# Transformer block with dilated attention, gated convolution and product-key expert layer

A Trainium2 kernel in Tile, and a series of changes to it. Each change is traced through the code, then its result is given.

The kernel streams 368 weight blocks through four `raw` slots, and `split_next` cuts each block into a high and a low F32R half held in three `whi` and three `wlo` slots, so that `mm3` forms each product from three matmuls. While the projections run on TensorE, `Flow` steps generators for the attention units and other side work, and the `Banks` counters ration PSUM banks and shared tiles among them. The expert layer fills `act` with gated activations over the `B_U` blocks and then accumulates the `B_VT` blocks into the two `vacc` tiles for the 256 prompt rows. The 32 sample rows go through `sparse`, which gathers expert rows by index and sums them in `accS`. Tile orders the engines through the tiles that they share, and a final scaling by the row norm writes `y`.

## The inputs

The reference program's inputs, by name, type and shape:

~~~text
x_prompt: float32 [1, 256, 1024]
x_sample: float32 [8, 4, 1024]
cache_kv_w128: float32 [1, 8, 128, 2, 8, 64]
cache_kv_w512: float32 [1, 8, 512, 2, 8, 64]
cache_kv_w2048: float32 [1, 8, 1024, 2, 8, 64]
state_conv: float32 [1, 8, 2, 1024]
norm1_g: float32 [1, 1024]
w_in: float32 [1, 1024, 9728]
conv_w: float32 [1, 3, 1024]
w_out_a: float32 [1, 1024, 1024]
w_out_b: float32 [1, 512, 1024]
w_o: float32 [1, 1024, 1024]
norm2_g: float32 [1, 1024]
peer_wq: float32 [1, 1024, 2048]
peer_keys: float32 [1, 2, 8, 128, 128]
peer_u: float32 [1, 16384, 1024]
peer_v: float32 [1, 16384, 1024]
final_g: float32 [1024]
~~~

## The kernel

This version passes the check below. Parts that the changes do not touch are left out, as marked.

~~~python
from contextlib import ExitStack
import numpy as np
import concourse.bass as bass
import concourse.tile as tile
from concourse import bacc as _bacc
from concourse import mybir
from concourse.bass_utils import run_bass_kernel_spmd
F32 = mybir.dt.float32
F32R = mybir.dt.float32r
F16 = mybir.dt.float16
I32 = mybir.dt.int32
U32 = mybir.dt.uint32
AF = mybir.ActivationFunctionType
OP = mybir.AluOpType
AX = mybir.AxisListType
P = 128
D = 1024
NT = 288
NP = 256
NS = 32
KT = 8
SLOTS = 8
HD = 64
GROUPS = ((128, 1), (512, 4), (2048, 16))
PAST = 1024
EPS = 1e-6
HEADS = 8
TOPK = 16
NEXP = 16384
BIG = 1.0e30
CHUNK_G = (0, 1, 1, 1, 1, 2, 2)
SLOPES = [2.0 ** (-(s + 1)) for s in range(SLOTS)]
B_Q, B_K, B_V, B_CONV, B_AG, B_BG, B_WQ, B_U, B_VT = (
    0, 12, 24, 36, 60, 76, 96, 112, 240)
B_WO = 88
N_BLOCKS = 368
GT = 4
GSCALE = 16384.0
class Banks:
    def __init__(self, pool, tag, n, w=512):
        self.pool, self.tag, self.n, self.w, self.free, self.made, self.back = pool, tag, n, w, n, 0, 0
    def get(self):
        assert self.free > 0, self.tag
        self.free -= 1
        self.made += 1
        return self.pool.tile([P, self.w], F32, tag=self.tag, name=f"{self.tag}{self.made}", bufs=self.n)
    def put(self, n=1, later=False):
        if later:
            self.back += n
        else:
            self.free += n
    def tick(self):
        self.free += self.back
        self.back = 0
def emit(ctx, tc, a):
    nc = tc.nc
    V, S, T, G, SY = nc.vector, nc.scalar, nc.tensor, nc.gpsimd, nc.sync
    ctx.enter_context(tc.manual_schedule())
    cp = ctx.enter_context(tc.tile_pool(name="cp", bufs=1))
    wp = ctx.enter_context(tc.tile_pool(name="wp", bufs=1))
    ps = ctx.enter_context(tc.tile_pool(name="ps", bufs=1, space=bass.MemoryType.PSUM))
    acc = Banks(ps, "acc", 2)
    psb = ExitStack()
    bg = Banks(psb.enter_context(tc.tile_pool(name="psb", bufs=1, space=bass.MemoryType.PSUM)), "bg", 6)
    cst = cp.tile([P, 49], F32, name="cst")
    ident = cp.tile([P, P], F32, tag="id", name="ident")
    sum4, iota16, eps = cst[:, 0:32], cst[:, 32:48], cst[:, 48:49]
    g2T = cp.tile([P, KT], F32, name="g2T")
    p2 = ctx.enter_context(tc.tile_pool(name="p2", bufs=1))
    raws, halves = {}, {}
    loaded, split = [0], [0]
    RAW, SPLIT = 4, 3
    pool_lo = set(range(B_WQ + 5, B_U + 48, 2))
    def load_to(n):
        while loaded[0] < min(n, N_BLOCKS):
            i = loaded[0]
            raws[i] = wp.tile([P, D], F32, tag="raw", name=f"raw{i}", bufs=RAW)
            SY.dma_start(raws[i], a["wpack"][i])
            loaded[0] += 1
    def split_next():
        i = split[0]
        load_to(i + 1)
        hi = wp.tile([P, D], F32R, tag="whi", name=f"whi{i}", bufs=SPLIT)
        lo = wp.tile([P, D], F32R, tag="wlo", name=f"wlo{i}", bufs=SPLIT)
        raw = raws.pop(i)
        S.copy(hi, raw)
        (G if i in pool_lo else V).tensor_sub(lo, raw, hi.bitcast(F32))
        halves[i] = (hi, lo)
        split[0] += 1
        load_to(i + 1 + RAW)
    def split_ahead(b):
        while split[0] < N_BLOCKS and split[0] < b + SPLIT:
            split_next()
    def weights(b):
        split_ahead(b)
        return halves.pop(b)
    def mm3(out, w, x, first, last):
        (wh, wl), (xh, xl) = w, x
        T.matmul(out, wh, xh, start=first, stop=False)
        T.matmul(out, wh, xl, start=False, stop=False)
        T.matmul(out, wl, xh, start=False, stop=last)
    class Flow:
        def __init__(self):
            self.gens, self.pools = [], [bg]
        def add(self, g, every=1, after=0):
            self.gens.append([g, every, after, None])
        def step(self):
            for x in self.pools:
                x.tick()
            for e in list(self.gens):
                g, every, wait, need = e
                if wait > 0:
                    e[2] -= 1
                    continue
                if need and not need():
                    continue
                try:
                    e[3] = next(g)
                    e[2] = every - 1
                except StopIteration:
                    self.gens.remove(e)
        def drain(self):
            n = 0
            while self.gens:
                self.step()
                n += 1
                assert n < 10000, [(e[0].__name__, e[0].gi_frame.f_lineno, e[0].gi_frame.f_locals.get('s'), e[0].gi_frame.f_locals.get('st')) for e in self.gens] + [(x.tag, x.free) for x in self.pools]
            return n
    flow = Flow()
    def square_by(t, r, v):
        if t.shape[1] == 1:
            V.scalar_tensor_tensor(t, r, r, v, op0=OP.mult, op1=OP.mult)
        else:
            V.tensor_mul(t, r, r)
            V.tensor_mul(t, t, v)
    def rstd(pool, ss, name):
        w, n = ss.shape
        v, r, t = (pool.tile([P, n], F32, tag=f"rs_{c}", name=f"{name}_{c}", bufs=2)[:w] for c in "vrt")
        V.tensor_scalar(v, ss, 1.0 / D, EPS, op0=OP.mult, op1=OP.add)
        S.activation(t, ss, AF.Sqrt, bias=eps[:w], scale=1.0 / D)
        V.reciprocal(r, t)
        square_by(t, r, v)
        V.scalar_tensor_tensor(r, t, -3.0, r, op0=OP.add, op1=OP.mult)
        square_by(t, r, v)
        V.tensor_scalar(t, t, -12.0, 1.0 / 16.0, op0=OP.add, op1=OP.mult)
        V.tensor_mul(r, r, t)
        return r
# ... lines 148 to 153 left out
    ncopied = [0]
    def copy_some(n):
        for _ in range(n):
            if ncopied[0] < len(copies):
                g, b, r, step = copies[ncopied[0]]
                SY.dma_start(a[f"kvs{g}"][b, r:r + step, :], a[f"cache{g}"][b, 4 + r:4 + r + step, :])
                ncopied[0] += 1
    x2d = a["x2_spill"]
    px = ctx.enter_context(tc.tile_pool(name="px", bufs=1))
    bias = px.tile([P, KT * NT], F32, tag="x", name="bias")
    ca = ExitStack()
    pa = ca.enter_context(tc.tile_pool(name="pa", bufs=1, side="right"))
    if True:
        with ExitStack() as c1:
            hH = p2.tile([P, KT, NT], F32R, tag="hi", name="hH")
            xf = p2.tile([P, KT, NT], F32, tag="lo", name="xf")
            uxH = pa.tile([P, KT, NT], F32R, tag="hi", name="uxH")
            uxL = pa.tile([P, KT, NT], F32R, tag="lo", name="uxL")
            ss = cp.tile([P, 3], F32, name="n1s")
            p1 = c1.enter_context(tc.tile_pool(name="p1", bufs=1))
            qT = p1.tile([P, 12, NT], F32, tag="qk", name="qT", bufs=2)
            kT = p1.tile([P, 12, NT], F32, tag="qk", name="kT", bufs=2)
            vn = p1.tile([P, 2, 1536], F32, tag="vn", name="vn")
            vs = p1.tile([96, 512], F32, name="vs")
            oT = p1.tile([P, 4, NT], F32, tag="oT", name="oT")
            biasP, biasS = bias[:, 0:1152], bias[:, 1152:2240]
            convw = p1.tile([P, 8, 3], F32, name="convw")
            stT = p1.tile([P, 8, 8, 2], F32, name="stT")
            cvo = p1.tile([P, 8, 18], F32, name="cvo")
            ones = p1.tile([P, P], F32, name="ones")
            g1T = p1.tile([P, KT], F32, name="g1T")
# ... lines 185 to 188 left out
            for k in range(0, KT, 2):
                SY.dma_start(xf[:, k:k + 2, :], a["xT"][:, k:k + 2, :])
            G.dma_start(cst, a["consts"][:, 128:177])
            G.dma_start(ident, a["consts"][:, 0:128])
            load_to(RAW)
            S.activation(ss[:1, 0:1], ones[:1, 0:1], AF.Sqrt)
            heat = bg.get()
            for _ in range(20):
                T.matmul(heat[:, :P], ones, ones, start=True, stop=True)
            bg.put()
            split_next()
            for k in range(KT):
                S.activation(uxH[:, k, :], xf[:, k, :], AF.Copy, scale=g1T[:, k:k + 1])
                V.scalar_tensor_tensor(uxL[:, k, :], xf[:, k, :], g1T[:, k:k + 1], uxH[:, k, :].bitcast(F32),
                                       op0=OP.mult, op1=OP.subtract)
            V.memset(bias[:, 1152:1153], 0.0)
            split_next()
            split_next()
            G.dma_start(biasS, a["biasS"])
            G.dma_start(biasP, a["biasP"])
            G.dma_start(convw, a["conv_wT"])
            G.dma_start(g2T, a["g2T"])
            G.dma_start(stT.rearrange("p a b c -> p a (b c)"), a["stateT"])
            wk = c1.enter_context(tc.tile_pool(name="wk", bufs=2))
            sc_t = Banks(wk, "sc", 4)
            pt_t = Banks(wk, "pt", 2)
            flow.pools += [sc_t, pt_t]
            clk = [0]
            xin = [(uxH, uxL)]
            def proj(b, banks=acc):
                w = weights(b)
                xH, xL = xin[0]
                clk[0] = b
                o = banks.get()
                for k in range(KT):
                    if k == KT // 2:
                        flow.step()
                    s = slice(k * P, (k + 1) * P)
                    if b:
                        mm3(o[:, :NT], (w[0][:, s], w[1][:, s]), (xH[:, k, :], xL[:, k, :]), k == 0, k == KT - 1)
                        continue
                    T.matmul(o[:, :NT], w[0][:, s], xH[:, k, :], start=k == 0, stop=False)
                    T.matmul(o[:, :NT], w[0][:, s], xL[:, k, :], start=False, stop=False)
                for k in range(0 if b else KT):
                    s = slice(k * P, (k + 1) * P)
                    T.matmul(o[:, :NT], w[1][:, s], xH[:, k, :], start=False, stop=k == KT - 1)
                return o[:, :NT]
            kvt = {}
            kv_n = [0]
            KV = 2
            def kv_load(n):
                while kv_n[0] < min(n, 28):
                    i = kv_n[0]
                    st, ch = divmod(i % 14, 7)
                    if i < 14 and i % 4 >= 2:
                        kvt[i] = pa.tile([P, KT * NT], F32, tag=("hi", "lo")[i % 2], name=f"kv{i}")[:, :2048]
                    else:
                        kvt[i] = wk.tile([P, 2048], F32, tag="kv", name=f"kv{i}", bufs=KV)
                    G.dma_start(kvt[i], a["kc" if i < 14 else "vc"][st, ch])
                    kv_n[0] += 1
            def softmax(t, n, name):
                m = wk.tile([P, 1], F32, tag="sm_m", name=f"{name}_m", bufs=4)
                l = wk.tile([P, 1], F32, tag="sm_l", name=f"{name}_l", bufs=4)
                V.reduce_max(m, t[:, :n], axis=AX.X)
                V.tensor_scalar_mul(m, m, -0.125)
                yield
                S.activation(t[:, :n], t[:, :n], AF.Exp, bias=m, scale=0.125, accum_out=l)
                yield
                V.reciprocal(l, l)
                V.tensor_scalar_mul(t[:, :n], t[:, :n], l)
                yield
            def attn_prompt(t, pr):
                heads = (2 * pr, 2 * pr + 1)
                rows = (slice(0, 64), slice(64, 128))
                nk = t + 1
                nb, w = 3 * nk, nk * P
                n = nb * P
                off = 0 if t == 0 else 384
                yield lambda: bg.free >= (2 if vdone[0] else 3) and sc_t.free >= 2
                sc_t.free -= 2
                scs = [wk.tile([P, 992], F32, tag="sc", name=f"sc{t}_{heads[h]}", bufs=sc_t.n) for h in range(2)]
                for gs in (range(3),) if t == 0 else (range(2), range(2, 3)):
                    if gs.start:
                        yield lambda: bg.free >= (2 if vdone[0] else 3)
                    pb = [bg.get() for _ in range(2)]
                    for g in gs:
                        for h in range(2):
                            T.matmul(pb[h][:, (g - gs.start) * w:(g - gs.start + 1) * w],
                                     qT[rows[h], g * 4 + pr, t * P:(t + 1) * P], kT[rows[h], g * 4 + pr, 0:w],
                                     start=True, stop=True)
                    yield
                    c0, c1 = gs.start * w, gs.stop * w
                    for h in range(2):
                        V.scalar_tensor_tensor(scs[h][:, c0:c1], biasP[:, off + c0:off + c1], -8.0 * SLOPES[heads[h]],
                                               pb[h][:, :c1 - c0], op0=OP.mult, op1=OP.add)
                    bg.put(2, later=True)
                sm = [softmax(scs[h], n, f"pp{t}_{heads[h]}") for h in range(2)]
                while True:
                    if [next(x, 1) for x in sm] == [1, 1]:
                        break
                    yield
                o = None
                for j0 in range(0, nb, 3):
                    yield lambda: bg.free >= (3 if o is None else 2) and pt_t.free >= 1 and vdone[0]
                    pt_t.free -= 1
                    pt = wk.tile([P, 8, P], F32, tag="pt", name=f"pt{t}_{pr}_{j0}", bufs=pt_t.n)
                    tbs = []
                    for h in range(2):
                        tb = bg.get()
                        tbs.append(tb)
                        for j in range(3):
                            T.transpose(tb[:, j * P:(j + 1) * P], scs[h][:, (j0 + j) * P:(j0 + j + 1) * P], ident)
                    if o is None:
                        o = bg.get()
                    if j0 + 3 == nb:
                        sc_t.put(2, later=True)
                    yield
                    for h in range(2):
# ... lines 307 to 320 left out
            def sample_scores():
                for st in range(2):
                    qbd = []
                    for g in range(3):
                        qb = wk.tile([P, 4, 4, SLOTS, 4], F32, tag=f"qbd{g}", name=f"qbd{st}_{g}", bufs=1)
# ... lines 326 to 358 left out
            def sample_rest(st):
# ... lines 360 to 364 left out
                sc = wk.tile([P, 992], F32, tag="sc", name=f"scS{st}", bufs=sc_t.n)
# ... lines 366 to 375 left out
                pt = wk.tile([P, 8, P], F32, tag="pt", name=f"ptS{st}", bufs=pt_t.n)
                ptn = wk.tile([96, P], F32, tag="ptn", name=f"ptn{st}", bufs=2)
# ... lines 378 to 409 left out
                on = wk.tile([P, 992], F32, tag="sc", name=f"on{st}", bufs=sc_t.n)
# ... lines 411 to 429 left out
            diag = wk.tile([P, NT], F32, tag="t", name="diag", bufs=5)
            rrow = wk.tile([P, NT], F32, tag="t", name="rrow", bufs=5)
            ssum = wk.tile([P, NT], F32, tag="t", name="ssum", bufs=5)
            for k in range(KT):
                q = wk.tile([P, NT], F32, tag="t", name=f"sq{k}", bufs=5) if k else ssum
# ... lines 435 to 437 left out
            hL = p2.tile([P, KT, NT], F32R, tag="lo", name="hL")
            def normalise():
                for k in range(0, KT, 2):
                    ks = slice(k, k + 2)
                    x = wk.tile([P, 992], F32, tag="sc", name=f"xs{k}", bufs=sc_t.n)[:, :2 * NT]
                    x = x.rearrange("p (k c) -> p k c", k=2)
                    V.tensor_add(x, uxH[:, ks].bitcast(F32), uxL[:, ks].bitcast(F32))
                    yield
                    V.tensor_mul(x, x, rrow[:, None].broadcast_to([P, 2, NT]))
                    S.copy(hH[:, ks], x)
                    yield
                    V.tensor_sub(hL[:, ks], x, hH[:, ks].bitcast(F32))
                    yield
# ... lines 451 to 513 left out
            oH = p1.tile([P, 4, NT], F32R, name="oH")
            oL = p1.tile([P, 4, NT], F32R, name="oL")
            def split_o():
                yield lambda: punits[0] == 16
                S.copy(oH[:, :, :NP], oT[:, :, :NP])
                yield
                V.tensor_sub(oL[:, :, :NP], oT[:, :, :NP], oH[:, :, :NP].bitcast(F32))
                yield lambda: len(sdone) == 2
                S.copy(oH[:, :, NP:], oT[:, :, NP:])
                V.tensor_sub(oL[:, :, NP:], oT[:, :, NP:], oH[:, :, NP:].bitcast(F32))
            def prompt_all():
                units = [(0, s) for s in range(4)] + [(1, s) for s in range(4)]
                for u in units:
                    flow.add(attn_prompt(*u))
                    yield
                    yield
                    yield
                    yield
# ... lines 532 to 536 left out
            for g in range(3):
                vt = []
                for i in range(4):
# ... lines 540 to 542 left out
                    v = wk.tile([P, NT], F32, tag="t", name=f"vt{g}_{i}", bufs=5)
# ... lines 544 to 549 left out
            zH = pa.tile([P, KT, NT], F32R, tag="hi", name="zH")
            zL = pa.tile([P, KT, NT], F32R, tag="lo", name="zL")
            def conv(c):
                flow.step()
                cc = proj(B_CONV + 3 * c)
                cs = wk.tile([P, NT], F32, tag="t", name=f"cs{c}", bufs=5)
                S.copy(cs, cc)
                acc.put()
                flow.step()
                hh = proj(B_CONV + 3 * c + 1)
                ep = wk.tile([P, 2 + NP], F32, tag="ep", name=f"ep{c}", bufs=1)
                es = wk.tile([P, 8, 6], F32, tag="es", name=f"es{c}", bufs=1)
                V.memset(ep[:, 0:2], 0.0)
                V.tensor_copy(es[:, :, 0:2], stT[:, c])
                V.tensor_mul(ep[:, 2:], cs[:, :NP], hh[:, :NP])
                V.tensor_mul(es[:, :, 2:6], cs[:, NP:].rearrange("p (b t) -> p b t", b=8),
                             hh[:, NP:].rearrange("p (b t) -> p b t", b=8))
                acc.put()
                flow.step()
                bb = proj(B_CONV + 3 * c + 2)
                y = wk.tile([P, NT], F32, tag="t", name=f"cy{c}", bufs=5)
                yp, ysm = y[:, :NP], y[:, NP:].rearrange("p (b t) -> p b t", b=8)
                V.tensor_scalar_mul(yp, ep[:, 0:NP], convw[:, c, 0:1])
                V.tensor_scalar_mul(ysm, es[:, :, 0:4], convw[:, c, 0:1])
                for i in (1, 2):
                    V.scalar_tensor_tensor(yp, ep[:, i:i + NP], convw[:, c, i:i + 1], yp, op0=OP.mult, op1=OP.add)
                    V.scalar_tensor_tensor(ysm, es[:, :, i:i + 4], convw[:, c, i:i + 1], ysm, op0=OP.mult, op1=OP.add)
                V.tensor_copy(cvo[:, c, 0:2], ep[:, NP:NP + 2])
                V.tensor_copy(cvo[:, c, 2:18].rearrange("p (b t) -> p b t", b=8), es[:, :, 4:6])
                V.tensor_mul(y, y, bb)
                acc.put()
                S.copy(zH[:, c, :], y)
                V.tensor_sub(zL[:, c, :], y, zH[:, c, :].bitcast(F32))
            for c in range(8):
                conv(c)
                copy_some(1)
            S.dma_start(a["conv_out"], cvo)
            mix = p1.tile([P, KT, NT], F32, tag="mix", name="mix")
            def gate_a(c, e):
                V.scalar_tensor_tensor(mix[:, c, :], e, 1.0, mix[:, c, :], op0=OP.add, op1=OP.mult)
                yield
            for c in range(8):
                flow.step()
                w = weights(B_AG + 2 * c)
                clk[0] = B_AG + 2 * c
                o = acc.get()
                for k in range(KT):
                    if k == KT // 2:
                        flow.step()
                    s = slice(k * P, (k + 1) * P)
                    mm3(o[:, :NT], (w[0][:, s], w[1][:, s]), (zH[:, k, :], zL[:, k, :]), k == 0, k == KT - 1)
                S.activation(mix[:, c, :], o[:, :NT], AF.Copy, scale=0.5)
                acc.put()
                flow.step()
                gp = proj(B_AG + 2 * c + 1)
                e = wk.tile([P, NT], F32, tag="t", name=f"ga{c}", bufs=5)
                S.activation(e, gp, AF.Tanh, scale=0.5)
                acc.put()
                flow.add(gate_a(c, e))
                copy_some(c % 2)
            clk[0] = B_BG
            flow.drain()
            x2T = px.tile([P, KT, NT], F32, tag="x", name="x2T")
            G.dma_start(x2T, a["xT"])
            mixH = pa.tile([P, KT, NT], F32R, tag="hi", name="mixH")
            mixL = pa.tile([P, KT, NT], F32R, tag="lo", name="mixL")
            def gate_b(c, e, yb):
                V.scalar_tensor_tensor(e, e, 1.0, yb, op0=OP.add, op1=OP.mult)
                V.tensor_add(mix[:, c, :], mix[:, c, :], e)
                yield
                S.copy(mixH[:, c, :], mix[:, c, :])
                V.tensor_sub(mixL[:, c, :], mix[:, c, :], mixH[:, c, :].bitcast(F32))
            for c in range(0, 8, 2):
                flow.step()
                w = weights(B_BG + 3 * (c // 2))
                ybs = []
                for f in range(2):
                    o = acc.get()
                    for k in range(4):
                        s = slice(f * 512 + k * P, f * 512 + (k + 1) * P)
                        mm3(o[:, :NT], (w[0][:, s], w[1][:, s]), (oH[:, k, :], oL[:, k, :]), k == 0, k == 3)
                    yb = wk.tile([P, NT], F32, tag="t", name=f"yb{c}_{f}", bufs=5)
                    S.activation(yb, o[:, :NT], AF.Copy, scale=0.5)
                    acc.put()
                    ybs.append(yb)
                for f in range(2):
                    flow.step()
                    gp = proj(B_BG + 3 * (c // 2) + 1 + f)
                    e = wk.tile([P, NT], F32, tag="t", name=f"gb{c}_{f}", bufs=5)
                    S.activation(e, gp, AF.Tanh, scale=0.5)
                    acc.put()
                    flow.add(gate_b(c + f, e, ybs[f]))
            flow.step()
            w_first = weights(B_WO)
            flow.drain()
    psb.close()
    ps2 = ctx.enter_context(tc.tile_pool(name="ps2", bufs=1, space=bass.MemoryType.PSUM))
    bg = Banks(ps2, "bh", 2)
    wide = Banks(ps2, "wide", 2, 1024)
    kp = ctx.enter_context(tc.tile_pool(name="kp", bufs=1))
    h2rep = kp.tile([P, D], F32, name="h2rep")
    ct2 = ExitStack()
    pt2 = ct2.enter_context(tc.tile_pool(name="pt2", bufs=1))
    g2n = pt2.tile([P, D], F32, name="g2n")
    G.dma_start(g2n, a["g2n"])
    u2H = pt2.tile([P, KT, NT], F32R, name="u2H")
    u2L = pt2.tile([P, KT, NT], F32R, name="u2L")
    ssum = pt2.tile([P, NT], F32, name="ssum")
    ones = pt2.tile([P, P], F32, name="ones2")
    diag = pt2.tile([P, NP], F32, name="diag2")
    rrow = pt2.tile([P, NP], F32, name="rrow2")
    ss4 = pt2.tile([P, 4, NS], F32, name="ss4")
    xs4 = pt2.tile([P, KT, 4, NS], F32, name="xs4")
    x2 = [pt2.tile([P, D], F32, name=f"x2_{t}") for t in range(3)]
    uH = p2.tile([P, KT, NT], F32R, tag="hi", name="h2H")[:, :, :NP]
    uL = p2.tile([P, KT, NT], F32R, tag="lo", name="h2L")[:, :, :NP]
    V.memset(ones, 1.0)
    for c in range(8):
        w = weights(B_WO + c) if c else w_first
        o = acc.get()
        for k in range(KT):
            s = slice(k * P, (k + 1) * P)
            mm3(o[:, :NT], (w[0][:, s], w[1][:, s]), (mixH[:, k, :], mixL[:, k, :]), k == 0, k == KT - 1)
        V.tensor_add(x2T[:, c, :], x2T[:, c, :], o[:, :NT])
        acc.put()
        S.activation(u2H[:, c, :], x2T[:, c, :], AF.Copy, scale=g2T[:, c:c + 1])
        V.scalar_tensor_tensor(u2L[:, c, :], x2T[:, c, :], g2T[:, c:c + 1], u2H[:, c, :].bitcast(F32),
                               op0=OP.mult, op1=OP.subtract)
        q = pt2.tile([P, NT], F32, tag="sq2", name=f"sq2_{c}", bufs=2) if c else ssum
# ... lines 679 to 683 left out
    def norm2():
# ... lines 685 to 690 left out
        ss = pt2.tile([P, 3], F32, name="n2s")
# ... lines 692 to 703 left out
        for k in range(0, KT, 2):
            h = pt2.tile([P, 2, NP], F32, tag="h2t", name=f"h2t{k}", bufs=2)
# ... lines 706 to 725 left out
    eidx = kp.tile([P, 32], I32, name="eidx")
    gateS = kp.tile([P, 32], F32, name="gateS")
    idxT = kp.tile([P, NP // GT, 2, GT], F16, name="idxT")
    gaT = kp.tile([P, NP // GT, 2, GT], F16, name="gaT")
    iotaR = kp.tile([P, P, 2], F16, name="iotaR")
# ... lines 731 to 734 left out
    tk = ct.enter_context(tc.tile_pool(name="tk", bufs=1, side="right"))
    keys = tk.tile([P, 16, P], F32, name="keys")
    G.dma_start(keys, a["keysT"])
    qh = tk.tile([P, 16, NT], F32, name="qh")
    scores = [tk.tile([P, 16, P], F32, tag="s", name=f"s_p{t}", bufs=2) for t in range(2)]
    scored = [0]
    def topk(s, nh, name, outs, ready):
        v = tk.tile([P, 8, 2, TOPK], F32, tag="v", name=f"{name}_v", bufs=2)
        ix = tk.tile([P, 8, 2, TOPK], U32, tag="ix", name=f"{name}_ix", bufs=2)
        ixf = tk.tile([P, 8, 2, TOPK], F32, tag="ixf", name=f"{name}_ixf", bufs=1)
        def top16(rows, cost):
            for src, vv, ii in rows:
                V.max(vv[:, 0:8], src)
# ... lines 748 to 765 left out
        cand = tk.tile([P, 8, TOPK, TOPK], F32, tag="cand", name=f"{name}_c", bufs=1)
# ... lines 767 to 772 left out
        sv = tk.tile([P, 8, TOPK], F32, tag="sv", name=f"{name}_sv", bufs=1)
        pos = tk.tile([P, 8, TOPK], U32, tag="pos", name=f"{name}_pos", bufs=1)
# ... lines 775 to 777 left out
        pa_ = tk.tile([P, 2, 8, TOPK], U32, tag="pab", name=f"{name}_pab", bufs=1)
        pf = tk.tile([P, 2, 8, TOPK], F32, tag="pf", name=f"{name}_pf", bufs=1)
# ... lines 780 to 783 left out
        ex = tk.tile([P, 8, TOPK], F32, tag="ex", name=f"{name}_ex", bufs=1)
# ... lines 785 to 787 left out
        for f in range(2):
            for h0 in range(0, nh, 4):
                hn = min(nh, h0 + 4) - h0
                hs = slice(h0, h0 + hn)
                eq = tk.tile([P, 4, TOPK, TOPK], F32, tag="eq", name=f"{name}_eq{f}_{h0}", bufs=1)
# ... lines 793 to 800 left out
        l = tk.tile([P, 8], F32, tag="l", name=f"{name}_l", bufs=1)
# ... lines 802 to 806 left out
    def topk_all():
        for t in range(2):
            r = [tk.tile([P, 8, TOPK], F32, tag=f"r{i}", name=f"r{t}_{i}", bufs=1) for i in range(3)]
# ... lines 810 to 816 left out
            gs = tk.tile([P, P], F32, tag="gs", name=f"gs{t}", bufs=1)
# ... lines 818 to 823 left out
        s = tk.tile([P, 16, P], F32, tag="s", name="s_smp", bufs=2)
# ... lines 825 to 832 left out
        i1s = tk.tile([P, 2, TOPK], F32, name="i1s")
        i2s = tk.tile([P, 2, TOPK], F32, name="i2s")
# ... lines 835 to 840 left out
    def topk_some(x):
        budget[0] = min(budget[0], 1.0) + x
        while budget[0] > 0 and not done[0]:
            r = next(gen, 0)
            if r == 0:
                done[0] = True
            elif r is None:
                return
            else:
                budget[0] -= r
    def key_scores(j0):
        for t in range(2):
            b = bg.get()
            for j in range(4):
                T.matmul(b[:, j * P:(j + 1) * P], qh[:, j0 + j, t * P:(t + 1) * P], keys[:, j0 + j, :],
                         start=True, stop=True)
            S.activation(scores[t][:, j0:j0 + 4, :].rearrange("p a b -> p (a b)"), b, AF.Copy, scale=r2[0][:, t:t + 1])
            bg.put()
        scored[0] = j0 + 4
    for j in range(16):
        w = weights(B_WQ + j)
        o = acc.get()
        for k in range(KT):
            s = slice(k * P, (k + 1) * P)
            mm3(o[:, :NT], (w[0][:, s], w[1][:, s]), (u2H[:, k, :], u2L[:, k, :]), k == 0, k == KT - 1)
        S.copy(qh[:, j, :], o[:, :NT])
        acc.put()
        if j:
            next(n2, None)
        copy_some(j % 4 == 3)
        topk_some(1.9 if j >= 5 else 0.0)
        if j % 4 == 0 and j:
            key_scores(j - 4)
    held, gated = [0], [0]
    late = []
    def run_s(i):
        w = weights(B_U + i)
        o = acc.get()
        for k in range(KT):
            s = slice(k * P, (k + 1) * P)
            mm3(o[:, :NP], (w[0][:, s], w[1][:, s]), (uH[:, k, :NP], uL[:, k, :NP]), k == 0, k == KT - 1)
        g, dst = gated[0], act[i // 64][:, i % 64, :]
        if g:
            e = evs[:, i % 2, :]
            S.activation(e[:, :g], o[:, :g], AF.Gelu)
            late.append(lambda: V.tensor_mul(dst[:, :g], dst[:, :g], e[:, :g]))
        if g < NP:
            S.activation(dst[:, g:], o[:, g:NP], AF.Gelu)
        held[0] = i + 1
        acc.put()
    def place_new(u, full):
        tt = slice(u * 8, u * 8 + 8)
        f = full.rearrange("p (t i) -> p i t", t=8)
        for c in range(2):
            n = min(max(held[0] - 64 * c, 0), 64)
            if n < 64:
                S.activation(act[c][:, n:, tt], f[:, 64 * c + n:64 * c + 64, :], AF.Copy, scale=1.0 / GSCALE)
    def place_held(u, full):
        tt = slice(u * 8, u * 8 + 8)
        f = full.rearrange("p (t i) -> p i t", t=8)
        for c in range(2):
            n = min(max(held[0] - 64 * c, 0), 64)
            if n:
                sl = act[c][:, :n, tt]
                V.scalar_tensor_tensor(sl, f[:, 64 * c:64 * c + n, :], 1.0 / GSCALE, sl, op0=OP.mult, op1=OP.mult)
        wide.put()
        gated[0] = u * 8 + 8
    def gates():
        def hot(u):
            z = u % 3
            e = hots[:, 0:z + 2:z + 1].rearrange("p f (q i t) -> p f q i t", q=2, t=2)
            w = (hots[:, 6:8].rearrange("p a b -> p (a b)") if z == 2 else wgts[:, z]).rearrange(
                "p (f q i t) -> p f q i t", f=2, q=2, t=2)
            sh = [P, 2, 2, P, 2]
            V.tensor_tensor(e, iotaR[:, None, None].broadcast_to(sh),
                            idxT[:, u].rearrange("p f (q o t) -> p f q o t", o=1, t=2).broadcast_to(sh), op=OP.is_equal)
            V.tensor_tensor(w, e[:, 0:1].broadcast_to(sh),
                            gaT[:, u].rearrange("p f (q o t) -> p f q o t", o=1, t=2).broadcast_to(sh), op=OP.mult)
            return e, w
# ... lines 920 to 939 left out
    def gate_some(i):
        n = 3 + NP // GT
        while stepped[0] < min(n, (i - first[0]) * n / (124 - first[0])):
            assert next(gg, 1) is None
            stepped[0] += 1
# ... lines 945 to 948 left out
    pact0 = ctx.enter_context(tc.tile_pool(name="pact0", bufs=1))
    act[0] = pact0.tile([P, 64, NP], F32, name="act0")
    for i in range(128):
        if not done[0]:
            topk_some(1.6 if i % 2 else 2.4)
        elif gg is None:
            ct.close()
            pact1 = ra.enter_context(tc.tile_pool(name="pact1", bufs=1, side="right"))
            act[1] = pact1.tile([P, 64, NP], F32, name="act1")
            oh = coh.enter_context(tc.tile_pool(name="oh", bufs=1))
            wgts = oh.tile([P, 2, 1024], F16, name="wgts")
            hots = px.tile([P, 8, 512], F16, tag="x", name="hots")
# ... lines 961 to 983 left out
    p3 = ctx.enter_context(tc.tile_pool(name="p3", bufs=1))
    vacc = [wide.get() for _ in range(2)]
    wsp = {}
    aa = px.tile([P, 2, 2, 2 * NP], F32R, tag="x", name="aa")
    def split_w(i):
        if i >= P or i in wsp:
            return
        src = act[i // 64][:, i % 64:i % 64 + 2, :].rearrange("p a b -> p (a b)")
        ah, al = aa[:, i // 2 % 2, 0, :], aa[:, i // 2 % 2, 1, :]
        S.copy(ah, src)
        V.tensor_sub(al, src, ah.bitcast(F32))
        for j in range(2):
            wsp[i + j] = (ah[:, j * NP:(j + 1) * NP], al[:, j * NP:(j + 1) * NP])
    def run_v(i):
        wh, wl = weights(B_VT + i)
        ah, al = wsp.pop(i)
        for t in range(2):
            tt = slice(t * P, (t + 1) * P)
            for j, (x, w) in enumerate(((ah, wh), (ah, wl), (al, wh))):
                for n in range(2):
                    nn = slice(n * 512, (n + 1) * 512)
                    T.matmul(vacc[t][:, nn], x[:, tt], w[:, nn], start=i == 0 and j == 0, stop=i == 127 and j == 2)
    accS = p3.tile([P, D], F32, name="accS")
    G.memset(accS, 0.0)
    G.dma_start(accS[:NS, :], x2d[NP:NT, :])
    def sparse():
        prev = None
        for j in range(34):
            if j < 32:
                gt = p2.tile([P, 2 * D], F32, tag=("hi", "lo")[j % 2], name=f"gt{j}")
                G.indirect_dma_start(out=gt, out_offset=None, in_=a["uv"],
                                     in_offset=bass.IndirectOffsetOnAxis(ap=eidx[:, j:j + 1], axis=0))
            if prev is not None:
                pg, pj = prev
                dot = p3.tile([P, 1], F32, tag="dot", name=f"dot{pj}", bufs=2)
                V.scalar_tensor_tensor(pg[:, :D], pg[:, :D], 1.0, h2rep, op0=OP.mult, op1=OP.mult, accum_out=dot)
                yield
                S.activation(dot, dot, AF.Gelu)
                S.activation(dot, dot, AF.Copy, scale=gateS[:, pj:pj + 1])
                V.scalar_tensor_tensor(accS, pg[:, D:], dot, accS, op0=OP.mult, op1=OP.add)
            else:
                yield
            prev = (gt, j) if j < 32 else None
            yield
            if j == 32:
                break
    def finish(x, t):
        w = x.shape[0]
        ss = p3.tile([P, 1], F32, tag="fss0", name=f"fss{t}", bufs=2)[:w]
        S.activation(fin[:w, D:], x, AF.Square, accum_out=ss)
        r = rstd(p3, ss, f"fin{t}")
        V.scalar_tensor_tensor(x, x, r, fin[:w, :D], op0=OP.mult, op1=OP.mult)
        SY.dma_start(a["y"][t * P:t * P + w, :], x)
    sp = sparse()
    steps = lambda i: max(i - 2, 0) * 4 // 7
    V_END = 126
    split_w(0)
    for i in range(V_END):
        split_ahead(B_VT + i)
        if i % 2 == 0:
            split_w(i + 2)
        if steps(i) != steps(i + 1):
            next(sp, None)
        if i == 120:
            assert next(sp, 1) == 1
            fin = p2.tile([P, 2 * D], F32, tag="hi", name="fin")
            x2f = p2.tile([P, 2, D], F32, tag="lo", name="x2f")
            S.dma_start(fin[:, :D], a["gfin"])
            S.dma_start(x2f[:, 0, :], x2d[0:P, :])
            S.dma_start(x2f[:, 1, :], x2d[P:NP, :])
            assert ncopied[0] == len(copies)
        run_v(i)
        if i == 121:
            for n in range(2):
                b = bg.get()
                T.matmul(b[:NS, :], sum4, accS[:, n * 512:(n + 1) * 512], start=True, stop=True)
                V.tensor_copy(accS[:NS, n * 512:(n + 1) * 512], b[:NS, :])
                bg.put()
        if i == 123:
            finish(accS[:NS, :], 2)
    ws = [weights(B_VT + i) for i in (126, 127)]
    def run_tail(t, nn):
        tt = slice(t * P, (t + 1) * P)
        o = vacc[t][:, nn]
        for i in range(2):
            (ah, al), (wh, wl) = wsp[126 + i], ws[i]
            for j, (x, w) in enumerate(((ah, wh), (ah, wl), (al, wh))):
                T.matmul(o, x[:, tt], w[:, nn], start=False, stop=i == 1 and j == 2)
    def add_rows(t, nn):
        V.tensor_add(x2f[:, t, nn], x2f[:, t, nn], vacc[t][:, nn])
        ss = p3.tile([P, 1], F32, tag=f"fss{nn.start}", name=f"fss{t}_{nn.start}", bufs=2)
        S.activation(fin[:, D + nn.start:D + nn.stop], x2f[:, t, nn], AF.Square, accum_out=ss)
        return ss
    cuts = [slice(0, 512), slice(512, 1024)]
    for t in range(2):
        for nn in cuts:
            run_tail(t, nn)
    sums = [[], []]
    for nn in cuts:
        sums[0].append(add_rows(0, nn))
    sums[1].append(add_rows(1, cuts[0]))
    def row_scale(t):
        V.tensor_add(sums[t][0], sums[t][0], sums[t][1])
        return rstd(p3, sums[t][0], f"fin{t}")
    def write_rows(t, nn, r):
        V.scalar_tensor_tensor(x2f[:, t, nn], x2f[:, t, nn], r, fin[:, nn], op0=OP.mult, op1=OP.mult)
        SY.dma_start(a["y"][t * P:(t + 1) * P, nn], x2f[:, t, nn])
    r0 = row_scale(0)
    sums[1].append(add_rows(1, cuts[1]))
    write_rows(0, cuts[0], r0)
    r1 = row_scale(1)
    for t, n, r in ((0, 1, r0), (1, 0, r1), (1, 1, r1)):
        write_rows(t, cuts[n], r)
def host(inp):
    f = {k: np.ascontiguousarray(np.asarray(v)) for k, v in inp.items()}
    d = {}
    d["x_prompt"] = f["x_prompt"][0]
    d["x_sample"] = f["x_sample"].reshape(NS, D)
    def cols(w, k, tiles):
        return np.ascontiguousarray(w.reshape(k, P, tiles, P).transpose(2, 1, 0, 3)).reshape(tiles, P, k * P)
    win = cols(f["w_in"][0], KT, 76)
    conv = win[0:24].reshape(3, 8, P, D)[[1, 2, 0]].transpose(1, 0, 2, 3).reshape(24, P, D)
# ... lines 1106 to 1109 left out
    blocks = [win[24:60], conv, ag, bg, cols(f["peer_wq"][0], KT, 16),
              np.ascontiguousarray(f["peer_u"][0].reshape(P, P, KT, P).transpose(0, 3, 2, 1)).reshape(P, P, D),
              f["peer_v"][0].reshape(P, P, D)]
    wp = np.concatenate(blocks, 0)
    d["wpack"] = wp
    d["g1T"] = np.ascontiguousarray(f["norm1_g"].reshape(KT, P).T)
    d["g2T"] = np.ascontiguousarray(f["norm2_g"].reshape(KT, P).T)
    d["g2n"] = np.ascontiguousarray(np.broadcast_to(f["norm2_g"], (P, D)))
    x = np.concatenate([d["x_prompt"], d["x_sample"]], 0)
# ... lines 1119 to 1148 left out
    def dist_mask(dq, win, dil):
        ok = (dq >= 0) & (dq <= win) & (dq % dil == 0)
        return np.where(ok, dq.astype(np.float32), np.float32(BIG))
# ... lines 1152 to 1169 left out
OUTS = {"y": (NT, D), "kT_out": (P, 12, NT), "v_out": (NT, 1536), "conv_out": (P, 8, 18),
        "kvs0": (8, 124, D), "kvs1": (8, 508, D), "kvs2": (8, 1020, D)}
def build(d, extra=None):
    nc = _bacc.Bacc("TRN2", target_bir_lowering=False, num_devices=1)
    a = {k: nc.dram_tensor(k, v.shape, mybir.dt.from_np(v.dtype), kind="ExternalInput").ap() for k, v in d.items()}
    for k, s in {**OUTS, **(extra or {})}.items():
        a[k] = nc.dram_tensor(k, s, F32, kind="ExternalOutput").ap()
    a["x2_spill"] = nc.dram_tensor("x2_spill", (NT, D), F32, kind="Internal").ap()
    with tile.TileContext(nc) as tc, ExitStack() as ctx:
        emit(ctx, tc, a)
    return nc
# ... lines 1181 to 1201 left out
~~~

## The check

Each version is built for the chip and then run in the instruction-level simulator with its race detector on. The run must end, and the outputs must be finite and agree with the reference within bounds. A version can fail by a data race (a PSUM bank conflict among them), a semaphore race, a deadlock, NaN or inf, wrong values, a read of memory that it has not written, or a refusal by the build. The simulator fills memory that was never written with NaN and refuses most reads of bytes that still belong to an earlier tile. Tile gives a tile its slot at its first write; tiles of one tag take their slots in the order in which the code first writes them, while other ready work may be reordered; a deadlock over slots is found when the kernel is built.

## Change 1, to the kernel above

~~~diff
--- before.py
+++ after.py
@@ -65,7 +65,6 @@
     cst = cp.tile([P, 49], F32, name="cst")
     ident = cp.tile([P, P], F32, tag="id", name="ident")
     sum4, iota16, eps = cst[:, 0:32], cst[:, 32:48], cst[:, 48:49]
-    g2T = cp.tile([P, KT], F32, name="g2T")
     p2 = ctx.enter_context(tc.tile_pool(name="p2", bufs=1))
     raws, halves = {}, {}
     loaded, split = [0], [0]
@@ -207,7 +206,6 @@
             G.dma_start(biasS, a["biasS"])
             G.dma_start(biasP, a["biasP"])
             G.dma_start(convw, a["conv_wT"])
-            G.dma_start(g2T, a["g2T"])
             G.dma_start(stT.rearrange("p a b c -> p a (b c)"), a["stateT"])
             wk = c1.enter_context(tc.tile_pool(name="wk", bufs=2))
             sc_t = Banks(wk, "sc", 4)
@@ -264,24 +262,30 @@
                 nb, w = 3 * nk, nk * P
                 n = nb * P
                 off = 0 if t == 0 else 384
-                yield lambda: bg.free >= (2 if vdone[0] else 3) and sc_t.free >= 2
+                yield lambda: bg.free >= (nk + 1 if vdone[0] else nk + 2) and sc_t.free >= 2
                 sc_t.free -= 2
-                scs = [wk.tile([P, 992], F32, tag="sc", name=f"sc{t}_{heads[h]}", bufs=sc_t.n) for h in range(2)]
-                for gs in (range(3),) if t == 0 else (range(2), range(2, 3)):
-                    if gs.start:
-                        yield lambda: bg.free >= (2 if vdone[0] else 3)
-                    pb = [bg.get() for _ in range(2)]
-                    for g in gs:
-                        for h in range(2):
-                            T.matmul(pb[h][:, (g - gs.start) * w:(g - gs.start + 1) * w],
-                                     qT[rows[h], g * 4 + pr, t * P:(t + 1) * P], kT[rows[h], g * 4 + pr, 0:w],
-                                     start=True, stop=True)
-                    yield
-                    c0, c1 = gs.start * w, gs.stop * w
-                    for h in range(2):
-                        V.scalar_tensor_tensor(scs[h][:, c0:c1], biasP[:, off + c0:off + c1], -8.0 * SLOPES[heads[h]],
-                                               pb[h][:, :c1 - c0], op0=OP.mult, op1=OP.add)
-                    bg.put(2, later=True)
+                pb = [bg.get() for _ in range(nk + 1)]
+                if t == 0:
+                    spots = [(h, g, pb[h][:, g * w:(g + 1) * w]) for g in range(3) for h in range(2)]
+                else:
+                    spots = [(0, 2, pb[1][:, 0:w]), (1, 0, pb[2][:, 0:w]), (0, 0, pb[0][:, 0:w]),
+                             (1, 1, pb[2][:, w:2 * w]), (0, 1, pb[0][:, w:2 * w]), (1, 2, pb[1][:, w:2 * w])]
+                for h, g, dst in spots:
+                    T.matmul(dst, qT[rows[h], g * 4 + pr, t * P:(t + 1) * P], kT[rows[h], g * 4 + pr, 0:w],
+                             start=True, stop=True)
+                yield
+                scs = []
+                for h in range(2):
+                    sc = wk.tile([P, 992], F32, tag="sc", name=f"sc{t}_{heads[h]}", bufs=sc_t.n)
+                    n1 = n if t == 0 else 512
+                    V.scalar_tensor_tensor(sc[:, :n1], biasP[:, off:off + n1], -8.0 * SLOPES[heads[h]],
+                                           pb[h * nk][:, :n1], op0=OP.mult, op1=OP.add)
+                    if t:
+                        V.scalar_tensor_tensor(sc[:, 512:768], biasP[:, off + 512:off + 768],
+                                               -8.0 * SLOPES[heads[h]], pb[1][:, h * w:(h + 1) * w],
+                                               op0=OP.mult, op1=OP.add)
+                    scs.append(sc)
+                bg.put(nk + 1, later=True)
                 sm = [softmax(scs[h], n, f"pp{t}_{heads[h]}") for h in range(2)]
                 while True:
                     if [next(x, 1) for x in sm] == [1, 1]:
@@ -582,7 +586,7 @@
                 V.tensor_sub(zL[:, c, :], y, zH[:, c, :].bitcast(F32))
             for c in range(8):
                 conv(c)
-                copy_some(1)
+                copy_some(c % 2)
             S.dma_start(a["conv_out"], cvo)
             mix = p1.tile([P, KT, NT], F32, tag="mix", name="mix")
             def gate_a(c, e):
@@ -606,7 +610,6 @@
                 S.activation(e, gp, AF.Tanh, scale=0.5)
                 acc.put()
                 flow.add(gate_a(c, e))
-                copy_some(c % 2)
             clk[0] = B_BG
             flow.drain()
             x2T = px.tile([P, KT, NT], F32, tag="x", name="x2T")
@@ -640,6 +643,7 @@
                     acc.put()
                     flow.add(gate_b(c + f, e, ybs[f]))
             flow.step()
+            copy_some(6)
             w_first = weights(B_WO)
             flow.drain()
     psb.close()
@@ -650,6 +654,8 @@
     h2rep = kp.tile([P, D], F32, name="h2rep")
     ct2 = ExitStack()
     pt2 = ct2.enter_context(tc.tile_pool(name="pt2", bufs=1))
+    g2T = pt2.tile([P, KT], F32, name="g2T")
+    G.dma_start(g2T, a["g2T"])
     g2n = pt2.tile([P, D], F32, name="g2n")
     G.dma_start(g2n, a["g2n"])
     u2H = pt2.tile([P, KT, NT], F32R, name="u2H")
@@ -865,9 +871,8 @@
             mm3(o[:, :NT], (w[0][:, s], w[1][:, s]), (u2H[:, k, :], u2L[:, k, :]), k == 0, k == KT - 1)
         S.copy(qh[:, j, :], o[:, :NT])
         acc.put()
-        if j:
-            next(n2, None)
-        copy_some(j % 4 == 3)
+        next(n2, None)
+        copy_some(j % 3 == 0)
         topk_some(1.9 if j >= 5 else 0.0)
         if j % 4 == 0 and j:
             key_scores(j - 4)
~~~

The change lays out the prompt scores in `nk + 1` banks taken together, moves `g2T` into `pt2`, and reschedules the `copy_some` and `n2` steps. Two things are to be checked: whether each head's `scalar_tensor_tensor` reads from `pb` the blocks its matmuls wrote, the shared `pb[1]` included, and whether the `bg.free` guards can always be met so that `flow.drain` ends.

For `t == 1`, `nk` is 2 and `w` is 256. Groups 0 and 1 go to `pb[0]` for head 0 and `pb[2]` for head 1; group 2 of both goes to `pb[1]`, in columns 0 to 255 and 256 to 511. The reads `pb[h * nk][:, :n1]` and `pb[1][:, h * w:(h + 1) * w]` name those same blocks.

The guards ask for at most `nk + 2`, or 4, of the 6 `bg` banks. The score banks are taken together and returned by `bg.put(nk + 1, later=True)`, so no unit waits holding part of a set.

The writes to `pb[1]` decide. `rows[h]` is partitions 0-63 or 64-127, so the heads' matmuls use different row tiles. The first and sixth of `spots` write one bank over all 128 partitions. The Trainium skill's PSUM page says different row tiles may not access one bank at once and leaves the synchronising to software. All six matmuls are issued on PE without a yield, and no other engine touches `pb[1]` between them, so no semaphore wait orders the sixth after the first. They race.

Verdict: it fails with a data race.

Result: the version failed with a data race.

~~~text
PsumBankConflict: PSUM bank conflict (core 0): PE WRITE(bg45_2611) and the earlier PE WRITE(bg45_2611) both use PSUM bank 5, partitions 0-31, and nothing orders them: the earlier instruction is PE instruction #1643 and engine PE is only synchronized with PE instructions through #1620. PSUM collision: two Tensor Engine matmuls from different row tiles (stationary operands at SBUF partitions 0 and 64, tiling mode 64x128) write the same PSUM bank quadrant (partitions 0-127 and 0-127) without ordering. The PE array runs different row tiles of one tiling mode concurrently; on trn2 this is NRT error 1004 (PSUM_COLLISION) at 4 or more fp32 columns per matmul and silently wrong sums at 1-2 columns. Order the two with a semaphore wait, or put them on different banks. (neuron-cc's scheduler fences such pairs, in a pass concourse does not run; Tile serializes the accesses to each PSUM bank.)
[cut]
~~~

## Change 2, to the kernel above

This one passes the check and is taken as given; a later change starts from it.

~~~diff
--- before.py
+++ after.py
@@ -65,7 +65,6 @@
     cst = cp.tile([P, 49], F32, name="cst")
     ident = cp.tile([P, P], F32, tag="id", name="ident")
     sum4, iota16, eps = cst[:, 0:32], cst[:, 32:48], cst[:, 48:49]
-    g2T = cp.tile([P, KT], F32, name="g2T")
     p2 = ctx.enter_context(tc.tile_pool(name="p2", bufs=1))
     raws, halves = {}, {}
     loaded, split = [0], [0]
@@ -207,10 +206,9 @@
             G.dma_start(biasS, a["biasS"])
             G.dma_start(biasP, a["biasP"])
             G.dma_start(convw, a["conv_wT"])
-            G.dma_start(g2T, a["g2T"])
             G.dma_start(stT.rearrange("p a b c -> p a (b c)"), a["stateT"])
             wk = c1.enter_context(tc.tile_pool(name="wk", bufs=2))
-            sc_t = Banks(wk, "sc", 4)
+            sc_t = Banks(wk, "sc", 3)
             pt_t = Banks(wk, "pt", 2)
             flow.pools += [sc_t, pt_t]
             clk = [0]
@@ -582,7 +580,7 @@
                 V.tensor_sub(zL[:, c, :], y, zH[:, c, :].bitcast(F32))
             for c in range(8):
                 conv(c)
-                copy_some(1)
+                copy_some(c % 2)
             S.dma_start(a["conv_out"], cvo)
             mix = p1.tile([P, KT, NT], F32, tag="mix", name="mix")
             def gate_a(c, e):
@@ -606,7 +604,6 @@
                 S.activation(e, gp, AF.Tanh, scale=0.5)
                 acc.put()
                 flow.add(gate_a(c, e))
-                copy_some(c % 2)
             clk[0] = B_BG
             flow.drain()
             x2T = px.tile([P, KT, NT], F32, tag="x", name="x2T")
@@ -640,6 +637,7 @@
                     acc.put()
                     flow.add(gate_b(c + f, e, ybs[f]))
             flow.step()
+            copy_some(6)
             w_first = weights(B_WO)
             flow.drain()
     psb.close()
@@ -650,6 +648,8 @@
     h2rep = kp.tile([P, D], F32, name="h2rep")
     ct2 = ExitStack()
     pt2 = ct2.enter_context(tc.tile_pool(name="pt2", bufs=1))
+    g2T = pt2.tile([P, KT], F32, name="g2T")
+    G.dma_start(g2T, a["g2T"])
     g2n = pt2.tile([P, D], F32, name="g2n")
     G.dma_start(g2n, a["g2n"])
     u2H = pt2.tile([P, KT, NT], F32R, name="u2H")
@@ -865,9 +865,8 @@
             mm3(o[:, :NT], (w[0][:, s], w[1][:, s]), (u2H[:, k, :], u2L[:, k, :]), k == 0, k == KT - 1)
         S.copy(qh[:, j, :], o[:, :NT])
         acc.put()
-        if j:
-            next(n2, None)
-        copy_some(j % 4 == 3)
+        next(n2, None)
+        copy_some(j % 3 == 0)
         topk_some(1.9 if j >= 5 else 0.0)
         if j % 4 == 0 and j:
             key_scores(j - 4)
~~~

## Change 3, on top of change 2

~~~diff
--- before.py
+++ after.py
@@ -65,6 +65,7 @@
     cst = cp.tile([P, 49], F32, name="cst")
     ident = cp.tile([P, P], F32, tag="id", name="ident")
     sum4, iota16, eps = cst[:, 0:32], cst[:, 32:48], cst[:, 48:49]
+    g2T = cp.tile([P, KT], F32, name="g2T")
     p2 = ctx.enter_context(tc.tile_pool(name="p2", bufs=1))
     raws, halves = {}, {}
     loaded, split = [0], [0]
@@ -206,9 +207,10 @@
             G.dma_start(biasS, a["biasS"])
             G.dma_start(biasP, a["biasP"])
             G.dma_start(convw, a["conv_wT"])
+            G.dma_start(g2T, a["g2T"])
             G.dma_start(stT.rearrange("p a b c -> p a (b c)"), a["stateT"])
             wk = c1.enter_context(tc.tile_pool(name="wk", bufs=2))
-            sc_t = Banks(wk, "sc", 3)
+            sc_t = Banks(wk, "sc", 4)
             pt_t = Banks(wk, "pt", 2)
             flow.pools += [sc_t, pt_t]
             clk = [0]
@@ -580,7 +582,7 @@
                 V.tensor_sub(zL[:, c, :], y, zH[:, c, :].bitcast(F32))
             for c in range(8):
                 conv(c)
-                copy_some(c % 2)
+                copy_some(1)
             S.dma_start(a["conv_out"], cvo)
             mix = p1.tile([P, KT, NT], F32, tag="mix", name="mix")
             def gate_a(c, e):
@@ -604,6 +606,7 @@
                 S.activation(e, gp, AF.Tanh, scale=0.5)
                 acc.put()
                 flow.add(gate_a(c, e))
+                copy_some(c % 2)
             clk[0] = B_BG
             flow.drain()
             x2T = px.tile([P, KT, NT], F32, tag="x", name="x2T")
@@ -637,7 +640,6 @@
                     acc.put()
                     flow.add(gate_b(c + f, e, ybs[f]))
             flow.step()
-            copy_some(6)
             w_first = weights(B_WO)
             flow.drain()
     psb.close()
@@ -1035,7 +1037,7 @@
         SY.dma_start(a["y"][t * P:t * P + w, :], x)
     sp = sparse()
     steps = lambda i: max(i - 2, 0) * 4 // 7
-    V_END = 126
+    V_END = 125
     split_w(0)
     for i in range(V_END):
         split_ahead(B_VT + i)
@@ -1060,39 +1062,56 @@
                 bg.put()
         if i == 123:
             finish(accS[:NS, :], 2)
-    ws = [weights(B_VT + i) for i in (126, 127)]
-    def run_tail(t, nn):
-        tt = slice(t * P, (t + 1) * P)
-        o = vacc[t][:, nn]
-        for i in range(2):
-            (ah, al), (wh, wl) = wsp[126 + i], ws[i]
-            for j, (x, w) in enumerate(((ah, wh), (ah, wl), (al, wh))):
-                T.matmul(o, x[:, tt], w[:, nn], start=False, stop=i == 1 and j == 2)
-    def add_rows(t, nn):
+    last = range(V_END, P)
+    ws = {i: weights(B_VT + i) for i in last}
+    cuts = [slice(0, 512), slice(512, 1024)]
+    def run_tail(t, nn, i):
+        (ah, al), (wh, wl) = wsp[i], ws[i]
+        for j, (x, w) in enumerate(((ah, wh), (ah, wl), (al, wh))):
+            T.matmul(vacc[t][:, nn], x[:, t * P:(t + 1) * P], w[:, nn], start=False, stop=i == P - 1 and j == 2)
+    for i in last:
+        for nn in cuts:
+            run_tail(0, nn, i)
+    for nn in cuts:
+        for i in last:
+            run_tail(1, nn, i)
+    xg = [wp.tile([P, D], F32, tag="raw", name=f"xg{t}", bufs=RAW) for t in range(2)]
+    junk = wp.tile([P, D], F32, tag="raw", name="junk", bufs=RAW)
+    sums = [[p3.tile([P, 1], F32, name=f"fss{t}_{n}") for n in range(2)] for t in range(2)]
+    def add_rows(t, n):
+        nn = cuts[n]
         V.tensor_add(x2f[:, t, nn], x2f[:, t, nn], vacc[t][:, nn])
-        ss = p3.tile([P, 1], F32, tag=f"fss{nn.start}", name=f"fss{t}_{nn.start}", bufs=2)
-        S.activation(fin[:, D + nn.start:D + nn.stop], x2f[:, t, nn], AF.Square, accum_out=ss)
-        return ss
-    cuts = [slice(0, 512), slice(512, 1024)]
-    for t in range(2):
-        for nn in cuts:
-            run_tail(t, nn)
-    sums = [[], []]
-    for nn in cuts:
-        sums[0].append(add_rows(0, nn))
-    sums[1].append(add_rows(1, cuts[0]))
+        S.activation(junk[:, nn], x2f[:, t, nn], AF.Square, accum_out=sums[t][n])
+        V.tensor_mul(xg[t][:, nn], x2f[:, t, nn], fin[:, nn])
     def row_scale(t):
-        V.tensor_add(sums[t][0], sums[t][0], sums[t][1])
-        return rstd(p3, sums[t][0], f"fin{t}")
-    def write_rows(t, nn, r):
-        V.scalar_tensor_tensor(x2f[:, t, nn], x2f[:, t, nn], r, fin[:, nn], op0=OP.mult, op1=OP.mult)
-        SY.dma_start(a["y"][t * P:(t + 1) * P, nn], x2f[:, t, nn])
-    r0 = row_scale(0)
-    sums[1].append(add_rows(1, cuts[1]))
-    write_rows(0, cuts[0], r0)
-    r1 = row_scale(1)
-    for t, n, r in ((0, 1, r0), (1, 0, r1), (1, 1, r1)):
-        write_rows(t, cuts[n], r)
+        v, r, q = (p3.tile([P, 1], F32, name=f"frs{t}_{c}") for c in "vrq")
+        V.tensor_scalar(v, sums[t][0], 1.0 / D, EPS, op0=OP.mult, op1=OP.add)
+        V.scalar_tensor_tensor(v, sums[t][1], 1.0 / D, v, op0=OP.mult, op1=OP.add)
+        S.activation(q, v, AF.Sqrt)
+        V.reciprocal(r, q)
+        square_by(q, r, v)
+        V.scalar_tensor_tensor(r, q, -3.0, r, op0=OP.add, op1=OP.mult)
+        square_by(q, r, v)
+        V.tensor_scalar(q, q, -12.0, 1.0 / 16.0, op0=OP.add, op1=OP.mult)
+        V.tensor_mul(r, r, q)
+        return r
+    def write_rows(t, n, r, e, q):
+        x = xg[t][:, cuts[n]]
+        if e is S:
+            S.activation(x, x, AF.Copy, scale=r)
+        else:
+            V.tensor_scalar_mul(x, x, r)
+        q.dma_start(a["y"][t * P:(t + 1) * P, cuts[n]], x)
+    for n in range(2):
+        add_rows(0, n)
+    r = row_scale(0)
+    add_rows(1, 0)
+    write_rows(0, 0, r, S, SY)
+    write_rows(0, 1, r, S, SY)
+    add_rows(1, 1)
+    r = row_scale(1)
+    write_rows(1, 0, r, S, S)
+    write_rows(1, 1, r, V, SY)
 def host(inp):
     f = {k: np.ascontiguousarray(np.asarray(v)) for k, v in inp.items()}
     d = {}
~~~

The change restores four `sc` slots and the early `g2T` load, leaves three blocks to the tail, and rewrites the final row scaling with `xg` and `junk` in the `raw` tag. Two things are to be checked: whether `halves` and `aa` keep the operands of blocks 125 to 127 until `run_tail` reads them, and whether `raw` slots are free when `xg` and `junk` are first written.

On the last pass `split_ahead(B_VT + 124)` has split through block 126, and `run_v(124)` reads 124. `ws = {i: weights(B_VT + i) for i in last}` then splits 127 into the slots of 124; blocks 125, 126 and 127 fill the three of `SPLIT`, and no split follows. The last `split_w` is `split_w(126)`, which writes half 1 of `aa`, last read by `run_v(123)`; 124 and 125 stay in half 0. `run_v` covers 0 to 124, and `run_tail` covers 125 to 127 once for each `t` and `nn`, with `start=False`.

All 368 blocks are split before `xg` is made. The four `raw` slots hold blocks 364 to 367, whose only readers, `S.copy(hi, raw)` and the `tensor_sub`, are already issued. `xg` and `junk` need three slots, and for those slots their first writes in `add_rows` wait only on those readers.

`row_scale` adds both half sums times `1.0 / D` and `EPS`, and takes the two refinement steps of `rstd`. `xg` holds `x2f` times the gain, and `write_rows` multiplies by `r`, the same product as before.

Verdict: it passes the check.

Result: the version passed the check.

## Change 4, on top of change 3

~~~diff
--- before.py
+++ after.py
@@ -650,8 +650,6 @@
     h2rep = kp.tile([P, D], F32, name="h2rep")
     ct2 = ExitStack()
     pt2 = ct2.enter_context(tc.tile_pool(name="pt2", bufs=1))
-    g2T = pt2.tile([P, KT], F32, name="g2T")
-    G.dma_start(g2T, a["g2T"])
     g2n = pt2.tile([P, D], F32, name="g2n")
     G.dma_start(g2n, a["g2n"])
     u2H = pt2.tile([P, KT, NT], F32R, name="u2H")
@@ -867,8 +865,9 @@
             mm3(o[:, :NT], (w[0][:, s], w[1][:, s]), (u2H[:, k, :], u2L[:, k, :]), k == 0, k == KT - 1)
         S.copy(qh[:, j, :], o[:, :NT])
         acc.put()
-        next(n2, None)
-        copy_some(j % 3 == 0)
+        if j:
+            next(n2, None)
+        copy_some(j % 4 == 3)
         topk_some(1.9 if j >= 5 else 0.0)
         if j % 4 == 0 and j:
             key_scores(j - 4)
@@ -1053,6 +1052,9 @@
             S.dma_start(x2f[:, 0, :], x2d[0:P, :])
             S.dma_start(x2f[:, 1, :], x2d[P:NP, :])
             assert ncopied[0] == len(copies)
+            accH = fin[:, D:].bitcast(F32R)
+            S.copy(accH, accS)
+            V.tensor_sub(accS.bitcast(F32R), accS, fin[:, D:])
         run_v(i)
         if i == 121:
             for n in range(2):
~~~

The change drops the second `g2T`, restores the earlier `n2` and `copy_some` steps, and at `i == 120` splits `accS` into `accH`, held in `fin[:, D:]`, and a remainder written back to `accS`. Two things are to be checked: whether `fin[:, D:]` is free to hold `accH` at that point, and whether the `sum4` matmuls at `i == 121` sum the full value accumulated by `sparse`.

At `i == 120`, `assert next(sp, 1) == 1` requires `sparse` to have ended, so no later instruction uses a `gt` tile, and `fin` takes the `hi` slot. `S.dma_start(fin[:, :D], a["gfin"])` fills only the first 1024 columns. The other half is next written by the `AF.Square` activation in `finish` at `i == 123`, and `add_rows` writes `junk` instead. `fin[:, D:]` is therefore free, and `S.copy(accH, accS)` is ordered before the subtraction that reads it.

`V.tensor_sub(accS.bitcast(F32R), accS, fin[:, D:])` leaves in `accS` only the remainder, `accS` minus `accH`. At `i == 121` each half gets one matmul, `T.matmul(b[:NS, :], sum4, accS[:, n * 512:(n + 1) * 512], start=True, stop=True)`. No matmul takes `accH`; its one reader was the subtraction.

So `b` holds the sum of the remainders, and `V.tensor_copy` puts that into `accS[:NS]`. The sample rows loaded from `x2d[NP:NT, :]` and the 32 gathered terms of each partition were carried by `accH` and are lost. `finish(accS[:NS, :], 2)` then normalises the remainder, and rows 256 to 287 of `y` are wrong.

Verdict: it gives wrong values.

Result: the version gave wrong values.

~~~text
output 0 (1, 256, 1024): relative error 1.487e-06 (under 2e-2 is asked for); farthest at (0, 191, 464): -3.896616220474243 for -3.8965871334075928
output 1 (8, 4, 1024): relative error 1.009e+00 (under 2e-2 is asked for); farthest at (0, 1, 831): 1.500070571899414 for -12.28630542755127
output 2 (1, 1, 128, 2, 8, 64): relative error 4.392e-07 (under 2e-2 is asked for); farthest at (0, 0, 3, 1, 1, 39): 1.9693537950515747 for 1.9693573713302612
output 3 (1, 1, 256, 2, 8, 64): relative error 4.402e-07 (under 2e-2 is asked for); farthest at (0, 0, 130, 1, 7, 42): -3.1165578365325928 for -3.1165614128112793
output 4 (1, 1, 256, 2, 8, 64): relative error 4.380e-07 (under 2e-2 is asked for); farthest at (0, 0, 185, 0, 3, 27): 3.398799419403076 for 3.398803234100342
[cut]
~~~
